# A change to a kernel

A Trainium2 kernel in Tile for eight cores. Each change is traced through the code before it is run; then its result is given, and at the end why.

## The inputs

From the reference program:

~~~python
D_MODEL = 1024
BATCH = 1
SEQ = 1024
DEPTH = 1
D_MIX = D_MODEL
EPS = 1e-6
NEG = -1e30
FORCE = 1e6
F_FLOOR = 1e-30
NSA_HEADS = 8
NSA_KV_GROUPS = 2
NSA_HD = 64
CMP_LEN = 32
CMP_STRIDE = 16
CMP_HID = 256
SEL_BLOCK = 64
SEL_TOPK = 16
SEL_QBLOCK = 32
WINDOW = 512
WIN_QBLOCK = 128
HG_HEADS = 4
HG_DK = 128
HG_DV = 128
HG_CHUNK = 64
D_FF = 2752
NSA_WIDTH = NSA_HEADS * NSA_HD
HG_WIDTH = HG_HEADS * HG_DV
KV_W = NSA_KV_GROUPS * NSA_HD
IN_SIZES = (NSA_WIDTH, KV_W, KV_W, KV_W, KV_W, KV_W, KV_W, NSA_HEADS * 3,
            HG_HEADS * HG_DK, HG_HEADS * HG_DK, HG_WIDTH, HG_WIDTH)
IN_COLS = sum(IN_SIZES)
IN_SPLITS = tuple(int(v) for v in np.cumsum(IN_SIZES)[:-1])
kernel_name = "hymba_nsa_hgrn2_macaron_alibi"
_drawn_inputs = setup_float32
def setup_float32(seed: int = 0) -> dict:
    key = jax.random.key(0)
    ks = jax.random.split(key, 20)
    nrm = lambda k, shape, s: jax.random.normal(k, shape, jnp.float32) * s
    gain = lambda k, shape: 1.0 + 0.02 * jax.random.normal(k, shape, jnp.float32)
    L = DEPTH
    return {
        "x": jax.random.normal(ks[0], (BATCH, SEQ, D_MODEL), jnp.float32),
        "ffn1_norm": gain(ks[1], (L, D_MODEL)),
        "ffn1_w_gu": nrm(ks[2], (L, D_MODEL, 2 * D_FF), D_MODEL ** -0.5),
        "ffn1_w_down": nrm(ks[3], (L, D_FF, D_MODEL), D_FF ** -0.5),
        "mix_norm": gain(ks[4], (L, D_MODEL)),
        "w_in": nrm(ks[5], (L, D_MODEL, IN_COLS), D_MODEL ** -0.5),
        "cmp_pos_k": nrm(ks[6], (L, CMP_LEN, NSA_HD), 0.02),
        "cmp_pos_v": nrm(ks[7], (L, CMP_LEN, NSA_HD), 0.02),
        "cmp_k_w1": nrm(ks[8], (L, CMP_LEN * NSA_HD, CMP_HID), (CMP_LEN * NSA_HD) ** -0.5),
        "cmp_k_w2": nrm(ks[9], (L, CMP_HID, NSA_HD), CMP_HID ** -0.5),
        "cmp_v_w1": nrm(ks[10], (L, CMP_LEN * NSA_HD, CMP_HID), (CMP_LEN * NSA_HD) ** -0.5),
        "cmp_v_w2": nrm(ks[11], (L, CMP_HID, NSA_HD), CMP_HID ** -0.5),
        "hgrn_lower_bound": nrm(ks[12], (L, HG_HEADS * HG_DK), 0.1),
        "hgrn_out_norm": gain(ks[13], (L, HG_DV)),
        "w_out": nrm(ks[14], (L, D_MIX, D_MODEL), D_MIX ** -0.5),
        "ffn2_norm": gain(ks[15], (L, D_MODEL)),
        "ffn2_w_gu": nrm(ks[16], (L, D_MODEL, 2 * D_FF), D_MODEL ** -0.5),
        "ffn2_w_down": nrm(ks[17], (L, D_FF, D_MODEL), D_FF ** -0.5),
        "final_norm": gain(ks[18], (D_MODEL,)),
    }
def setup_float32(seed=0):
    import zlib
    import numpy as np
    out = dict(_drawn_inputs(seed))
    spreads = {}
    factors = {'ffn1_norm': 5.719,
     'mix_norm': 4.62,
     'cmp_pos_k': 200.0,
     'cmp_pos_v': 200.0,
     'hgrn_out_norm': 19.886,
     'ffn2_norm': 21.707,
     'final_norm': 24.589}
    for name, (base, spread) in spreads.items():
        noise = np.random.default_rng([zlib.crc32(name.encode()), seed]).standard_normal(out[name].shape)
        drawn = base * np.exp(spread * noise) if base else spread * noise
        out[name] = __import__('jax').numpy.asarray(drawn.astype(out[name].dtype))
    for name, factor in factors.items():
        out[name] = (out[name] * factor).astype(out[name].dtype)
    return out
def setup_inputs():
    return {k: jnp.asarray(v).astype(jnp.bfloat16) for k, v in setup_float32(0).items()}
~~~

## The kernel

This version passes the check below. Parts that the changes do not touch are left out, as marked.

~~~python
import numpy as np
import ml_dtypes
import concourse.bass as bass
from concourse import mybir
from concourse.replica_groups import CoreAddress, get_cc_xor_peer_info, get_dma_mask_from_physical, logical_to_physical_core_id
F32 = mybir.dt.float32
BF = mybir.dt.bfloat16
U8 = mybir.dt.uint8
ACT = mybir.ActivationFunctionType
OP = mybir.AluOpType
AX = mybir.AxisListType
GROUPS = [list(range(8))]
D = 1024
FF = 2752
EPS = 1e-6
LOG_FLOOR = float(np.log(np.float32(1e-30)))
LEVELS = (64, 32, 16, 8, 4, 2, 1)
BIG = -1e30
AUG = 98
def input_shard_spec():
    return {"x": (None, ("core_a", "core_b"), None)}
def _bf(a):
    return np.ascontiguousarray(np.asarray(a, np.float32)).astype(ml_dtypes.bfloat16)
def _constants():
    i = np.arange(128)
    ident = np.eye(128)
# ... lines 27 to 51 left out
    for l, h in enumerate(LEVELS):
        lm[:, l] = (s // (2 * h) == t // (2 * h)) & (s % (2 * h) < h) & (t % (2 * h) >= h)
    lm[:, len(LEVELS)] = s == t
    return _bf(cb), _bf(aug), _bf(slope), flag, lm
def kernel(tc, ins, outs):
    nc = tc.nc
# ... lines 58 to 62 left out
    lm_d = nc.inline_tensor(lm_np, name="lmd")
    x, out = ins["x"], outs[0]
    w_in = ins["w_in"][0]
    with (
        tc.sbuf_pool(name="const", bufs=1) as cp,
        tc.sbuf_pool(name="w", bufs=8) as wp,
        tc.sbuf_pool(name="dn", bufs=3) as dp,
        tc.sbuf_pool(name="act", bufs=1) as ap,
        tc.sbuf_pool(name="tmp", bufs=2) as tp,
        tc.sbuf_pool(name="pt", bufs=6) as ptp,
        tc.psum_pool(name="mm", bufs=4) as pm,
        tc.psum_pool(name="big", bufs=2) as pb,
    ):
        pid = nc.sync.partition_id()
        half = pid % 2
        def after(inst, target, sync=True):
            cls = mybir.DependencyClass.Sync if sync else mybir.DependencyClass.NoSync
            tc.add_manual_dep(inst.ins, target.ins.name, mybir.DependencyInfo(cls, mybir.DependencyReason.DATA), reason="order")
            return inst
        def bank(name, dt=F32, cols=512, tag="mm"):
            return pm.tile([128, cols], dt, name=name, tag=tag, bufs=1 if tag == "hg" else 3)
        cb = cp.tile([128, 896], BF, name="cb")
        nc.sync.dma_start(out=cb[:, 0:128], in_=cb_d[:, 0:128])
        xr = [ap.tile([128, D], BF, name=f"xr{t}", tag=f"xr{t}") for t in range(2)]
        nc.sync.dma_start(out=xr[0][:], in_=x[0, bass.ds(half * 128, 128), :])
        nc.sync.dma_start(out=xr[1][:], in_=x[0, bass.ds(128 - half * 128, 128), :])
        ident2 = cp.tile([128, 128], BF, name="ident2")
        nc.vector.tensor_scalar(ident2[:], cb[:, 0:128], 2.0, None, OP.mult)
        identh = cp.tile([128, 128], BF, name="identh")
        nc.vector.tensor_scalar(identh[:], cb[:, 0:128], 0.5, None, OP.mult)
        ident, m_diag, m_win = cb[:, 0:128], cb[:, 128:256], cb[:, 256:384]
        m_cmp = cb[:, 384:896].rearrange("p (i c) -> p i c", c=64)
        gn = cp.tile([8, 128], BF, name="gn")
        nc.sync.dma_start(out=gn[:], in_=ins["ffn1_norm"][0].rearrange("(a b) -> a b", b=128))
        mhalf = cp.tile([128, 8], F32, name="mhalf")
        nc.gpsimd.memset(mhalf[:], -0.5)
        zeros = cp.tile([128, 128], F32, name="zeros")
        gps = bank("gps", BF, 1024)
        nc.tensor.transpose(gps[:, 0:8], gn[:], ident[0:8, 0:8])
        gT = cp.tile([128, 8], F32, name="gT")
        nc.vector.tensor_copy(gT[:], gps[:, 0:8])
        def rstd_of(ss, n, scale):
            v = tp.tile([128, 8], F32, name="rv", tag="rv")
            nc.vector.tensor_scalar(v[:, :n], ss, scale, EPS, OP.mult, OP.add)
            r = tp.tile([128, 8], F32, name="rr", tag="rr")
            nc.gpsimd.tensor_tensor(r[:, :n], v[:, :n], mhalf[:, :n], OP.pow)
            return r
        def norm_T(src, g_idx, dst, make_half=None, eps=EPS, gain=None):
            ss = tp.tile([128, 2], F32, name="ss", tag="ss")
            v = tp.tile([128, 2], F32, name="v", tag="v")
            for n in range(2):
                if make_half:
                    make_half(n)
                junk = tp.tile([128, 512], BF, name="junk", tag="junk")
                nc.scalar.activation(junk[:], src[:, n * 512:(n + 1) * 512], ACT.Square, accum_out=ss[:, n: n + 1])
                if n == 0:
                    nc.vector.tensor_scalar(v[:, 0:1], ss[:, 0:1], 1.0 / D, eps, OP.mult, OP.add)
                else:
                    nc.vector.scalar_tensor_tensor(v[:, 1:2], ss[:, 1:2], 1.0 / D, v[:, 0:1], OP.mult, OP.add)
            r = tp.tile([128, 1], F32, name="rn", tag="rn")
            nc.gpsimd.tensor_tensor(r[:], v[:, 1:2], mhalf[:, 0:1], OP.pow)
            if dst is None:
                return r
            xn = tp.tile([128, D], BF, name="xn", tag="xn")
            for j in range(2):
                sl = slice(j * 512, (j + 1) * 512)
                if gain is None:
                    last = nc.vector.tensor_scalar(xn[:, sl], src[:, sl], r[:, 0:1], None, OP.mult)
                else:
                    last = nc.vector.scalar_tensor_tensor(xn[:, sl], src[:, sl], r[:, 0:1], gain[:, sl], OP.mult, OP.mult)
            for j in range(2):
                ps = bank("trp", BF, 1024)
                for k in range(4):
                    nc.tensor.transpose(ps[:, k * 128:(k + 1) * 128], xn[:, (4 * j + k) * 128:(4 * j + k + 1) * 128], ident)
                if gain is not None:
                    (nc.vector.tensor_copy if j else nc.scalar.copy)(dst[:, 4 * j: 4 * j + 4, :], ps[:, 0:512].rearrange("p (k r) -> p k r", r=128))
                    continue
                nc.vector.tensor_tensor(
                    dst[:, 4 * j: 4 * j + 4, :],
                    ps[:, 0:512].rearrange("p (k r) -> p k r", r=128),
                    gT[:, g_idx * 8 + 4 * j: g_idx * 8 + 4 * j + 4].unsqueeze(2).broadcast_to([128, 4, 128]),
                    OP.mult,
                )
            return last
        FH = FF // 2
        CH = [256, 256, 512, 352]
        w_gu, w_down = ins["ffn1_w_gu"][0], ins["ffn1_w_down"][0]
        gu1, dn1 = [], []
        def load_gu1(c):
            pair = []
            for s in range(2):
                t = wp.tile([128, 8, 512], BF, name="wgu", tag="w")
                nc.sync.dma_start(out=t[:, :, : CH[c]], in_=w_gu[:, bass.ds(half * FH + (s * FF + sum(CH[:c])), CH[c])].rearrange("(k p) c -> p k c", p=128))
                pair.append(t)
            gu1.append(pair)
        def load_dn1(j):
            t = dp.tile([128, 4, D], BF, name="wdn", tag="dn")
            n = 4 if j < 2 else 2
            nc.sync.dma_start(out=t[:, :n, :], in_=w_down[bass.ds(half * FH + 512 * j, n * 128), :].rearrange("(k p) c -> p k c", p=128))
            if j == 2:
                nc.sync.dma_start(out=t[:96, 2, :], in_=w_down[bass.ds(half * FH + 1280, 96), :])
            dn1.append(t)
        load_gu1(0)
# ... lines 166 to 171 left out
        mgain = cp.tile([128, D], BF, name="mgain", tag="gain")
        nc.sync.dma_start(out=mgain[:], in_=ins["mix_norm"][:, :].broadcast_to([128, D]))
        xT = ap.tile([128, 8, 256], BF, name="xT", tag="pta2")
        for t in range(2):
            normed = norm_T(xr[t][:], 0, xT[:, :, t * 128:(t + 1) * 128])
        after(nc.gpsimd.memset(zeros[:], 0.0), normed)
        yo = pb.tile([128, D], F32, name="yo", tag="big")
        yp = pb.tile([128, D], F32, name="yp", tag="big")
        acts = ap.tile([128, 11, 256], BF, name="acts", tag="pta1")
        def down1(y, t, tile_):
            w = 96 if t == 10 else 128
            for n in range(2):
                nc.tensor.matmul(y[:, n * 512:(n + 1) * 512], acts[:w, t, tile_ * 128:(tile_ + 1) * 128],
                                 dn1[t // 4][:w, t % 4, n * 512:(n + 1) * 512], start=(t == 0), stop=(t == 10))
        def own_half(n, t0, t1):
            sl = slice(n * 512, (n + 1) * 512)
            for t in range(t0, t1):
                w = 96 if t == 10 else 128
                nc.tensor.matmul(yo[:, sl], acts[:w, t, 0:128], dn1[t // 4][:w, t % 4, sl], start=False, stop=False)
        for n in range(2):
            nc.tensor.matmul(yo[:, n * 512:(n + 1) * 512], ident2[:], xr[0][:, n * 512:(n + 1) * 512], start=True, stop=False)
        t = 0
        for c in range(4):
            for i in range((CH[c] + 127) // 128):
                w = min(128, CH[c] - 128 * i)
                ps = bank("gu")
                for s in range(2):
                    for k in range(8):
                        nc.tensor.matmul(ps[:w, s * 256:(s + 1) * 256], gu1[c][s][:, k, i * 128: i * 128 + w], xT[:, k, :], start=(k == 0), stop=(k == 7))
                sg = tp.tile([128, 512], F32, name="sg", tag="sg")
                nc.scalar.activation(sg[:w, 0:256], ps[:w, 0:256], ACT.Silu)
                nc.vector.tensor_tensor(acts[:w, t, :], sg[:w, 0:256], ps[:w, 256:512], OP.mult)
                if t > 0:
                    down1(yp, t - 1, 1)
# ... lines 206 to 209 left out
        ysend = ap.tile([128, D], BF, name="ysend", tag="ysend")
        yrecv = ap.tile([128, D], BF, name="yrecv", tag="yrecv")
        nc.vector.tensor_copy(ysend[:, 0:512], yp[:, 0:512])
        nc.scalar.copy(ysend[:, 512:1024], yp[:, 512:1024])
        with tc.collective(replica_groups=GROUPS, shared_outs=[yrecv[:]], sems=1, stream="pair") as cc:
            for arm in tc.SwitchCoreId([mybir.EngineType.Pool], n=128):
                peer = get_cc_xor_peer_info(arm.logical, 1, node_id_4=arm.node_id_4)
                cc.remote_dma(yrecv[:], ysend[:], remote_sem=cc.sems[0], pid=peer.peer_pid, routing_id=peer.peer_routing_id, dma_engine_mask=peer.peer_dma_mask)
            cc.wait_inc(cc.sems[0], 16, acquire=[yrecv[:]])
        own_half(0, 7, 11)
        own_half(1, 0, 11)
        mine = ap.tile([128, 8, 128], BF, name="mine", tag="mine")
        peer_in = []
        for n in range(2):
            sl = slice(n * 512, (n + 1) * 512)
            peer_in.append(nc.tensor.matmul(yo[:, sl], ident, yrecv[:, sl], start=False, stop=True))
        norm_T(yo, 1, mine, eps=4 * EPS, gain=mgain)
        h1hi = ap.tile([128, D], BF, name="h1hi")
        nc.scalar.copy(h1hi[:], yo[:])
        h1lo = ap.tile([128, D], BF, name="h1lo", tag="pta2")
        nc.vector.tensor_tensor(h1lo[:], yo[:], h1hi[:], OP.subtract)
        got_peer = peer_in[0]
        def cols(c0, n):
            return w_in[:, c0: c0 + n].rearrange("(k p) c -> p k c", p=128)
        wkv = wp.tile([128, 8, 512], BF, name="wkv", tag="w")
        for g in range(2):
            for j, c0 in enumerate((512, 640, 768, 1024)):
                nc.sync.dma_start(out=wkv[:, :, g * 256 + 64 * j: g * 256 + 64 * j + 64], in_=cols(c0 + 64 * g, 64))
        wq = wp.tile([128, 8, 512], BF, name="wq", tag="w")
        nc.sync.dma_start(out=wq[:], in_=cols(0, 512))
        wv = wp.tile([128, 8, 512], BF, name="wv", tag="w")
        for g in range(2):
            for j, c0 in enumerate((896, 1152)):
                nc.sync.dma_start(out=wv[:, :, g * 128 + 64 * j: g * 128 + 64 * j + 64], in_=cols(c0 + 64 * g, 64))
        nc.sync.dma_start(out=wv[:, :, 256:280], in_=cols(1280, 24))
        whq, whg, whf, whi = [wp.tile([128, 8, 512], BF, name="wh", tag="w") for _ in range(4)]
        nc.sync.dma_start(out=cb[:, 128:896], in_=cb_d[:, 128:896])
        w2 = cp.tile([128, 4, 64], BF, name="w2")
        posr = cp.tile([32, 128], BF, name="posr")
# ... lines 249 to 251 left out
        q_aug = ap.tile([128, 1024], BF, name="q_aug")
        after(nc.gpsimd.memset(q_aug[:], 0.0), normed)
        nc.sync.dma_start(out=q_aug[64:66, :], in_=slope_d[bass.ds(pid, 1)].rearrange("a b c -> (a b) c"))
        k_aug = [ap.tile([128, 64 if b == 0 else 1024], BF, name=f"k_aug{b}") for b in range(3)]
        for b in range(3):
            nc.sync.dma_start(out=k_aug[b][64:98, :], in_=aug_d[:, b, 0: k_aug[b].shape[1]])
        flag = cp.tile([128, 2, 7, 4], F32, name="flag")
        nc.sync.dma_start(out=flag[:].rearrange("p a j h -> p (a j h)"), in_=flag_d[bass.ds(pid, 1)].rearrange("a p c -> (a p) c"))
        lm = cp.tile([128, 8, 128], U8, name="lm")
        nc.sync.dma_start(out=lm[:], in_=lm_d[:, :, :])
        onorm = cp.tile([128, 128], BF, name="onorm")
# ... lines 263 to 265 left out
        w1 = [wp.tile([128, 16, 256], BF, name="w1", tag="w") for _ in range(2)]
        def load_w1(j, gate):
            nm = ("cmp_k_w1", "cmp_v_w1")[j]
            for u in range(2):
                p0 = 64 * (u ^ j)
                after(nc.sync.dma_start(out=w1[j][p0: p0 + 64], in_=ins[nm][0][u * 1024:(u + 1) * 1024, :].rearrange("(l d) c -> d l c", d=64)), gate)
        PF = 518
        pg = ap.tile([128, 2, 8, PF], BF, name="pg", tag="allr")
# ... lines 274 to 277 left out
        def proj_T(w, n=4):
            ps = bank("pj")
            for j in range(n):
                for k in range(8):
                    m = nc.tensor.matmul(ps[:, j * 128:(j + 1) * 128], w[:, k, j * 128:(j + 1) * 128], mine[:, k, :], start=(k == 0), stop=(k == 7))
                    if j == 0 and k == 0:
                        first = m
            return ps, first, m
        def proj_rows(w, m=512):
            ps = bank("pr")
            for k in range(8):
                mm = nc.tensor.matmul(ps[:, 0:m], mine[:, k, :], w[:, k, 0:m], start=(k == 0), stop=(k == 7))
                if k == 0:
                    first = mm
            return ps, first, mm
        def chain(fn, prev, *a):
            ps, first, last_ = fn(*a)
            if prev is not None:
                after(first, prev, sync=False)
            return ps, last_
        ps, pe = chain(proj_T, None, wkv)
        nc.vector.tensor_copy(pay[:, 0:4, 128:384], ps[:, 0:256].unsqueeze(1).broadcast_to([128, 4, 256]))
        nc.scalar.copy(pay[:, 4:8, 128:384], ps[:, 256:512].unsqueeze(1).broadcast_to([128, 4, 256]))
        ps, pe = chain(proj_rows, pe, wv, 280)
# ... lines 302 to 307 left out
        ps, pe = chain(proj_T, pe, wq)
        nc.vector.tensor_scalar(pay[0:64, 0::2, 0:128], ps[0:64, :].rearrange("p (a c) -> p a c", c=128), 0.125, None, OP.mult)
        nc.scalar.mul(pay[0:64, 1::2, 0:128], ps[64:128, :].rearrange("p (a c) -> p a c", c=128), 0.125)
        with tc.collective(replica_groups=GROUPS, shared_outs=[got], sems=1, stream="qkv") as cc:
            inc = cc.remote_dma_broadcast_einops(got, pay, remote_sem=cc.sems[0], rearrange="R P S F -> S P R F")
            cc.wait_inc(cc.sems[0], inc, acquire=[got])
        zq, pe = chain(proj_T, pe, whq)
        zg, pe = chain(proj_rows, pe, whg)
        zf, pe = chain(proj_T, pe, whf)
        zv, pe = chain(proj_rows, pe, whi)
        qs = ap.tile([128, 512], BF, name="qs")
        silus.append(nc.scalar.activation(qs[:], zq[:], ACT.Silu))
        gh = ap.tile([128, 4, 128], F32, name="gh")
        silus.append(nc.scalar.activation(gh[:].rearrange("p a b -> p (a b)"), zg[:], ACT.Silu))
        nc.gpsimd.tensor_tensor(gh[:], gh[:], onorm[:].unsqueeze(1).broadcast_to([128, 4, 128]), OP.mult)
        vo = ap.tile([128, 512], BF, name="vo")
        nc.vector.tensor_copy(vo[:], zv[:])
        lf = ap.tile([128, 512], F32, name="lf", tag="lf")
        ko = ap.tile([128, 512], BF, name="ko")
        e = tp.tile([128, 512], F32, name="e", tag="d")
# ... lines 328 to 332 left out
        after(first_exp, tab, sync=False)
# ... lines 334 to 338 left out
        bo = ap.tile([128, 512], F32, name="bo")
# ... lines 340 to 343 left out
        upay = ap.tile([128, 516], BF, name="upay")
        ke = ap.tile([128, 512], BF, name="ke")
# ... lines 346 to 350 left out
        keT = ap.tile([128, 512], BF, name="keT")
        ps = bank("t4", BF, 1024, "hg")
# ... lines 353 to 359 left out
        ugot = ap.tile([128, 8, 516], BF, name="ugot", tag="ugot")
        with tc.collective(replica_groups=GROUPS, shared_outs=[ugot[:]], sems=1, stream="u") as cc:
            inc = cc.remote_dma_broadcast_einops(ugot[:], upay[:], remote_sem=cc.sems[0], repeat="R p f -> S p R f")
            cc.wait_inc(cc.sems[0], inc, acquire=[ugot[:]])
        qb = ap.tile([128, 4, 128], BF, name="qb")
        nc.scalar.activation(qb[:].rearrange("p a b -> p (a b)"), bo[:], ACT.Exp)
        nc.vector.tensor_tensor(qb[:].rearrange("p a b -> p (a b)"), qb[:].rearrange("p a b -> p (a b)"), qs[:], OP.mult)
        stk = [ap.tile([128, 1040], BF, name=f"stk{j}", tag=("stk0", "pta1")[j]) for j in range(2)]
# ... lines 368 to 374 left out
        def blocks(t, p0=0):
            return t[p0: p0 + 64, 0:1024].rearrange("p (r c) -> p r c", c=128)
# ... lines 377 to 384 left out
        gates = ap.tile([128, 8, 3], F32, name="gates")
# ... lines 386 to 389 left out
        for j in range(2):
            t = dp.tile([128, 4, D], BF, name="wo", tag="dn")
            after(nc.sync.dma_start(out=t[:], in_=ins["w_out"][0][j * 512:(j + 1) * 512, :].rearrange("(k p) c -> p k c", p=128)), got_qkv)
            wo.append(t)
        hsum = tp.tile([128, 4, 64], F32, name="hsum", tag="sg")
        ones1 = cp.tile([1, 64], BF, name="ones1")
        after(nc.gpsimd.memset(ones1[:], 1.0), normed)
        vc1 = ap.tile([64, 65], BF, name="vc1")
        after(nc.gpsimd.memset(vc1[:], 1.0), normed)
        ptc = ap.tile([64, 1024], BF, name="ptc", tag="stk0")
        def cmp_hidden(s):
            hid = bank("hid")
            for hh in range(2):
                for l in range(16):
                    nc.tensor.matmul(hid[:, hh * 65:(hh + 1) * 65], w1[s][:, l, hh * 128: hh * 128 + 128],
                                     stk[s][:, l: l + 16 * 64 + 1: 16], start=(l == 0), stop=(l == 15))
            hid4 = hid[:, 0:130].rearrange("p (a c) -> p a c", c=65)
            hb = tp.tile([128, 2, 1], F32, name="hb", tag="hb")
            nc.vector.tensor_copy(hb[:], hid4[:, :, 64:65])
            nc.vector.tensor_tensor(hsum[:, 2 * s: 2 * s + 2, :], hid4[:, :, 0:64], hb[:].broadcast_to([128, 2, 64]), OP.add)
        def cmp_attend():
            hg4 = tp.tile([128, 4, 64], BF, name="hg4", tag="hg4")
            nc.scalar.activation(hg4[:], hsum[:], ACT.Gelu_apprx_tanh)
            kvp = bank("kvp")
            for hh in range(2):
                nc.tensor.matmul(kvp[0:64, 0:64], w2[:, hh, :], hg4[:, hh, :], start=(hh == 0), stop=(hh == 1))
            for hh in range(2):
                nc.tensor.matmul(kvp[0:64, 64:128], hg4[:, 2 + hh, :], w2[:, 2 + hh, :], start=(hh == 0), stop=(hh == 1))
            nc.vector.tensor_copy(k_aug[0][0:64, :], kvp[0:64, 0:64])
            nc.vector.tensor_copy(vc1[:, 0:64], kvp[0:64, 64:128])
            ps = bank("s1c")
            for i in range(8):
                nc.tensor.matmul(ps[:, i * 64:(i + 1) * 64], q_aug[0:66, i * 128:(i + 1) * 128], k_aug[0][0:66, :], start=True, stop=False)
                nc.tensor.matmul(ps[:, i * 64:(i + 1) * 64], ident, m_cmp[:, i, :], start=False, stop=True)
            mc = tp.tile([128, 8], F32, name="mc", tag="mc")
            nc.vector.tensor_reduce(mc[:], ps[:].rearrange("p (i c) -> p i c", c=64), AX.X, OP.max)
            nmc = tp.tile([128, 8], BF, name="nmc", tag="nmc")
            nc.vector.tensor_scalar(nmc[:], mc[:], -1e20, -1.0, OP.max, OP.mult)
            ps = bank("mtc", BF, 1024)
            for i in range(8):
                nc.tensor.transpose(ps[0:1, i * 128:(i + 1) * 128], nmc[:, i: i + 1], ident)
            mrow = tp.tile([1, 1024], BF, name="mrow", tag="mrow", bufs=1)
            nc.scalar.copy(mrow[:], ps[0:1, :])
            for n in range(2):
                ps = bank("s2c")
                sl = slice(n * 512, (n + 1) * 512)
                nc.tensor.matmul(ps[0:64, :], k_aug[0][0:66, :], q_aug[0:66, sl], start=True, stop=False)
                nc.tensor.matmul(ps[0:64, :], ones1[:], mrow[:, sl], start=False, stop=False)
                for j in range(4):
                    nc.tensor.matmul(ps[0:64, j * 128:(j + 1) * 128], m_cmp[:, 4 * n + j, :], ident, start=False, stop=(j == 3))
                nc.scalar.activation(ptc[:, sl], ps[0:64, :], ACT.Exp)
        mx = ap.tile([128, 8, 2], F32, name="mx")
        nmx = ap.tile([128, 8, 2], BF, name="nmx")
        opay = ap.tile([128, 8, 64], BF, name="opay")
        def lo_of(b, i):
            return 0 if b == 1 else max(0, i - 4)
        def attend(ip):
            i0 = 2 * ip
            for i in (i0, i0 + 1):
                qi = q_aug[0:66, i * 128:(i + 1) * 128]
                for b in (1, 2):
                    lo = lo_of(b, i)
                    n = (i + 1 - lo) * 128
                    ps = pb.tile([128, 1024], F32, name="s1", tag="big")
                    for c0 in range(0, n, 512):
                        c1 = min(n, c0 + 512)
                        tail = c1 == n
                        win = b == 2 and i >= 4 and c0 == 0
                        nc.tensor.matmul(ps[:, c0:c1], qi, k_aug[b][0:66, lo * 128 + c0: lo * 128 + c1], start=True, stop=not (tail or win))
                        if win:
                            nc.tensor.matmul(ps[:, 0:128], ident, m_win, start=False, stop=not tail)
                        if tail:
                            nc.tensor.matmul(ps[:, n - 128:n], ident, m_diag, start=False, stop=True)
                    nc.vector.tensor_reduce(mx[:, i, b - 1: b], ps[:, 0:n], AX.X, OP.max)
            ii = slice(i0, i0 + 2)
            nc.vector.tensor_scalar(nmx[:, ii], mx[:, ii], -1e20, -1.0, OP.max, OP.mult)
            ps = bank("mt", BF, 1024)
            for j in range(2):
                nc.tensor.transpose(ps[0:2, j * 128:(j + 1) * 128], nmx[:, i0 + j, :], ident)
            nc.vector.tensor_copy(q_aug[96:98, i0 * 128: i0 * 128 + 256], ps[0:2, 0:256])
            yield
            pt = {}
            for i in (i0, i0 + 1):
                qi = q_aug[0:AUG, i * 128:(i + 1) * 128]
                for b in (1, 2):
                    lo = lo_of(b, i)
                    t = ptp.tile([128, 1024], BF, name="pt", tag="pt")
                    for k0 in range(lo, i + 1, 4):
                        k1 = min(i + 1, k0 + 4)
                        ps = bank("s2")
                        for kt in range(k0, k1):
                            o = ps[:, (kt - k0) * 128:(kt - k0 + 1) * 128]
                            extra = m_diag if kt == i else m_win if (b == 2 and kt == i - 4) else None
                            nc.tensor.matmul(o, k_aug[b][0:AUG, kt * 128:(kt + 1) * 128], qi, start=True, stop=extra is None)
                            if extra is not None:
                                nc.tensor.matmul(o, extra, ident, start=False, stop=True)
                        nc.scalar.activation(t[:, (k0 - lo) * 128:(k1 - lo) * 128], ps[:, 0:(k1 - k0) * 128], ACT.Exp)
                    pt[b, i] = t
            yield
            ps = bank("pvo")
            for j, i in enumerate((i0, i0 + 1)):
                c0 = 195 * j
                nc.tensor.matmul(ps[:, c0: c0 + 65], ptc[:, i * 128:(i + 1) * 128], vc1[:], start=True, stop=True)
                for b in (1, 2):
                    lo = lo_of(b, i)
                    for kt in range(lo, i + 1):
                        nc.tensor.matmul(ps[:, c0 + b * 65: c0 + b * 65 + 65], pt[b, i][:, (kt - lo) * 128:(kt - lo + 1) * 128],
                                         got[:, kt, 384 + 65 * (b - 1): 449 + 65 * (b - 1)], start=(kt == lo), stop=(kt == i))
            p4 = ps[:, 0:390].rearrange("p (a b d) -> p a b d", b=3, d=65)
            f = tp.tile([128, 2, 3], F32, name="f", tag="f")
# ... lines 500 to 502 left out
            oa = tp.tile([128, 2, 3, 64], F32, name="oa", tag="oa")
# ... lines 504 to 507 left out
        atb = ap.tile([128, 4, 128], BF, name="atb")
        after(nc.gpsimd.memset(atb[:], 0.0), normed)
        def level(l):
            aps = bank("aps", tag="hg")
            a3 = aps[:].rearrange("p (c t) -> p c t", t=128)
            if l < len(LEVELS):
                h = LEVELS[l]
                b4 = bo[:].rearrange("p (n two h) -> p n two h", two=2, h=h)
                d = tp.tile([128, 512], F32, name="d", tag="d")
                d4 = d[:].rearrange("p (n two h) -> p n two h", two=2, h=h)
                ref = b4[:, :, 0, h - 1: h].broadcast_to([128, 256 // h, h])
                nc.gpsimd.tensor_tensor(d4[:, :, 1, :], b4[:, :, 1, :], ref, OP.subtract)
                nc.gpsimd.tensor_tensor(d4[:, :, 0, :], ref, b4[:, :, 0, :], OP.subtract)
                z = tp.tile([128, 512], BF, name="z", tag="z")
                nc.scalar.activation(z[:], d[:], ACT.Exp)
                z4 = z[:].rearrange("p (n two h) -> p n two h", two=2, h=h)
                q4 = qs[:].rearrange("p (n two h) -> p n two h", two=2, h=h)
                k4 = ko[:].rearrange("p (n two h) -> p n two h", two=2, h=h)
                nc.vector.tensor_tensor(z4[:, :, 1, :], z4[:, :, 1, :], q4[:, :, 1, :], OP.mult)
                nc.vector.tensor_tensor(z4[:, :, 0, :], z4[:, :, 0, :], k4[:, :, 0, :], OP.mult)
                lhs, rhs = z, z
            else:
                lhs, rhs = ko, qs
            for c in range(4):
                sl = slice(c * 128, c * 128 + 128)
                nc.tensor.matmul(aps[:, sl], lhs[:, sl], rhs[:, sl], start=True, stop=True)
            if l < 2:
                h = LEVELS[l]
                for s0 in range(0, 128, 2 * h):
                    nc.vector.tensor_copy(atb[s0: s0 + h, :, s0 + h: s0 + 2 * h], a3[s0: s0 + h, :, s0 + h: s0 + 2 * h])
            else:
                nc.vector.copy_predicated(atb[:], lm[:, l, :].unsqueeze(1).broadcast_to([128, 4, 128]), a3)
        def states():
            wj = tp.tile([128, 7, 4], F32, name="wj", tag="wj")
            ej = tp.tile([128, 7, 4], F32, name="ej", tag="ej")
            got_u = nc.gpsimd.tensor_tensor(ej[:], ugot[:, 0:7, 512:516], flag[:, 0], OP.mult)
            nc.gpsimd.tensor_tensor(ej[:], ej[:], flag[:, 1], OP.add)
            nc.gpsimd.memset(wj[:, 6, :], 1.0)
            for j in range(5, -1, -1):
                nc.gpsimd.tensor_tensor(wj[:, j, :], wj[:, j + 1, :], ej[:, j + 1, :], OP.mult)
            nc.gpsimd.tensor_tensor(wj[:], wj[:], flag[:, 0], OP.mult)
            qw = []
            for j in range(7):
                if j % 2 == 0:
                    qt = ap.tile([128, 2, 4, 128], BF, name=f"qw{j}", tag=("xr1", "yrecv", "ysend", "qw6")[j // 2])
                nc.gpsimd.tensor_tensor(qt[:, j % 2], qb[:], wj[:, j, :].unsqueeze(2).broadcast_to([128, 4, 128]), OP.mult)
                qw.append(qt[:, j % 2])
            return got_u, qw
        mixT = ap.tile([128, 8, 128], BF, name="mixT", tag="xr0")
        def mix_T(src, k0):
            ps = bank("mtp", BF, 1024)
            for k in range(4):
                nc.tensor.transpose(ps[:, k * 128:(k + 1) * 128], src[:, k * 128:(k + 1) * 128], ident)
            return nc.vector.tensor_copy(mixT[:, k0: k0 + 4, :], ps[:, 0:512].rearrange("p (k r) -> p k r", r=128))
        def hgrn_out():
            ops = bank("ops", tag="hg")
            for c in range(4):
                sl = slice(c * 128, c * 128 + 128)
                nc.tensor.matmul(ops[:, sl], atb[:, c, :], vo[:, sl], start=True, stop=False)
                for j in range(7):
                    nc.tensor.matmul(ops[:, sl], qw[j][:, c, :], ugot[:, j, sl], start=False, stop=(j == 6))
            oss = tp.tile([128, 4], F32, name="oss", tag="oss")
            for c in range(4):
                osq = tp.tile([128, 128], BF, name="osq", tag="osq")
                nc.scalar.activation(osq[:], ops[:, c * 128:(c + 1) * 128], ACT.Square, accum_out=oss[:, c: c + 1])
            rs = rstd_of(oss[:], 4, 1.0 / 128)
            nc.gpsimd.tensor_tensor(gh[:], gh[:], rs[:, 0:4].unsqueeze(2).broadcast_to([128, 4, 128]), OP.mult)
            mixh = ap.tile([128, 512], BF, name="mixh")
            nc.vector.tensor_tensor(mixh[:].rearrange("p (c t) -> p c t", t=128), ops[:].rearrange("p (c t) -> p c t", t=128), gh[:], OP.mult)
            return mixh
        def qk_max(ip):
            next(steps[ip])
        def probs(ip):
            next(steps[ip])
        def values(ip):
            next(steps[ip], None)
        steps = [attend(ip) for ip in range(4)]
        qk_max(3)
        cmp_hidden(0)
        level(0)
        cmp_hidden(1)
        qk_max(2)
        cmp_attend()
        level(1)
        level(2)
        probs(3)
        qk_max(1)
        qk_max(0)
        level(3)
        values(3)
        level(4)
        got_u, qw = states()
        level(5)
        probs(2)
        level(6)
        values(2)
        level(7)
        probs(1)
        mixh = hgrn_out()
        values(1)
        probs(0)
        values(0)
        mix_T(mixh, 4)
        nc.scalar.preload_act_table(ACT.Silu)
        ogot = ap.tile([128, 8, 64], BF, name="ogot")
        with tc.collective(replica_groups=GROUPS, shared_outs=[ogot[:]], sems=1, stream="o") as cc:
            inc = cc.remote_dma_broadcast_einops(ogot[:], opay[:], remote_sem=cc.sems[0], rearrange="R P S F -> S P R F")
            cc.wait_inc(cc.sems[0], inc, acquire=[ogot[:]])
        ym = pb.tile([128, D], F32, name="ym", tag="big")
        def out_proj(k0, first):
            for n in range(2):
                for k in range(k0, k0 + 4):
                    nc.tensor.matmul(ym[:, n * 512:(n + 1) * 512], mixT[:, k, :], wo[k // 4][:, k % 4, n * 512:(n + 1) * 512],
                                     start=False, stop=(not first and k == k0 + 3))
        for n in range(2):
            for part in (h1hi, h1lo):
                nc.tensor.matmul(ym[:, n * 512:(n + 1) * 512], identh[:], part[:, n * 512:(n + 1) * 512], start=(part is h1hi), stop=False)
        out_proj(4, True)
        got_o = mix_T(ogot[:].rearrange("p r d -> p (r d)"), 0)
        out_proj(0, False)
        h2 = ap.tile([128, D], F32, name="h2", tag="pta2")
        NB = 6
        BW = [512, 512, 512, 512, 512, 192]
        def ffn_loads(w_gu, w_down):
            gu, dn = [], []
            for b in range(NB):
                pair = []
                gate = got_u if b < 3 else got_o
                for s in range(2):
                    t = wp.tile([128, 8, 512], BF, name="wgu", tag="w")
                    c0 = s * FF + b * 512
                    after(nc.sync.dma_start(out=t[:, :, : BW[b]], in_=w_gu[:, c0: c0 + BW[b]].rearrange("(k p) c -> p k c", p=128)), gate)
                    pair.append(t)
                gu.append(pair)
                t = dp.tile([128, 4, D], BF, name="wdn", tag="dn")
                nfull = BW[b] // 128
                gate = got_u if b < 1 else got_o
                after(nc.sync.dma_start(out=t[:, :nfull, :], in_=w_down[b * 512: b * 512 + nfull * 128, :].rearrange("(k p) c -> p k c", p=128)), gate)
                if BW[b] % 128:
                    after(nc.sync.dma_start(out=t[:64, nfull, :], in_=w_down[b * 512 + nfull * 128:, :]), gate)
                dn.append(t)
            return gu, dn
        def ffn(hT, loads):
            gu, dn = loads
            y = pb.tile([128, D], F32, name="y", tag="big")
            for b in range(NB):
                widths = [min(128, BW[b] - 128 * i) for i in range((BW[b] + 127) // 128)]
                ps = []
                for s in range(2):
                    p = bank("gu", tag=("mm", "hg")[s])
                    for i, w in enumerate(widths):
                        for k in range(8):
                            nc.tensor.matmul(p[:w, i * 128:(i + 1) * 128], gu[b][s][:, k, i * 128: i * 128 + w], hT[:, k, :], start=(k == 0), stop=(k == 7))
                    ps.append(p)
                a = tp.tile([128, 4, 128], BF, name="a", tag="a")
                sg = tp.tile([128, 512], F32, name="sg", tag="sg")
                spans = [(128, 0, 512)] if BW[b] == 512 else [(128, 0, 128), (64, 128, 256)]
                for np_, c0, c1 in spans:
                    nc.scalar.activation(sg[:np_, c0:c1], ps[0][:np_, c0:c1], ACT.Silu)
                    nc.vector.tensor_tensor(a[:].rearrange("p i r -> p (i r)")[:np_, c0:c1], sg[:np_, c0:c1], ps[1][:np_, c0:c1], OP.mult)
                order = [(i, n) for i in range(len(widths)) for n in range(2)] if b < NB - 2 else [(i, n) for n in range(2) for i in range(len(widths))]
                for i, n in order:
                        w = widths[i]
                        nc.tensor.matmul(y[:, n * 512:(n + 1) * 512], a[:w, i, :], dn[b][:w, i, n * 512:(n + 1) * 512],
                                         start=(b == 0 and i == 0), stop=(b == NB - 1 and i == len(widths) - 1))
            return y
        fgain = cp.tile([128, D], BF, name="fgain", tag="gain")
        after(nc.sync.dma_start(out=fgain[:], in_=ins["ffn2_norm"][:, :].broadcast_to([128, D])), got_u)
        hT2 = ap.tile([128, 8, 128], BF, name="hT2", tag="mine")
        normed2 = norm_T(ym, 2, hT2, gain=fgain)
        nc.vector.tensor_copy(h2[:], ym[:])
        y2 = ffn(hT2, ffn_loads(ins["ffn2_w_gu"][0], ins["ffn2_w_down"][0]))
        fnorm = cp.tile([128, D], BF, name="fnorm", tag="gain")
        after(nc.sync.dma_start(out=fnorm[:], in_=ins["final_norm"][:].unsqueeze(0).broadcast_to([128, D])), normed2)
        h3 = ap.tile([128, D], F32, name="h3", tag="ugot")
        def h3_half(n):
            sl = slice(n * 512, (n + 1) * 512)
            nc.vector.scalar_tensor_tensor(h3[:, sl], y2[:, sl], 0.5, h2[:, sl], OP.mult, OP.add)
        r = norm_T(h3, 2, None, h3_half)
        nc.vector.tensor_tensor(h3[:], h3[:], fnorm[:], OP.mult)
        res = ap.tile([128, D], BF, name="res", tag="ysend")
        nc.vector.tensor_scalar(res[:], h3[:], r[:, 0:1], None, OP.mult)
        allr = ap.tile([128, 8, D], BF, name="allr", tag="allr")
        after(nc.gpsimd.memset(allr[:], 0.0), normed2)
        with tc.collective(replica_groups=GROUPS, shared_outs=[allr[:]], sems=8, stream="fin") as cc:
            for arm in tc.SwitchCoreId([mybir.EngineType.Pool], n=128):
                rank = arm.logical % 8
                src_p = logical_to_physical_core_id(arm.logical, arm.node_id_4)
                dst_p = logical_to_physical_core_id(arm.logical - rank, arm.node_id_4)
                dst = CoreAddress.from_physical(dst_p)
                cc.remote_dma(allr[:, rank, :], res[:], remote_sem=cc.sems[rank], pid=dst.pnc, routing_id=dst.rid, dma_engine_mask=get_dma_mask_from_physical(src_p, dst_p))
                if rank == 0:
                    for s in range(8):
                        sp = logical_to_physical_core_id(arm.logical + s, arm.node_id_4)
                        cc.wait_inc(cc.sems[s], get_dma_mask_from_physical(sp, dst_p).bit_count(), acquire=[allr[:, s, :]])
        for s in range(8):
            nc.sync.dma_start(out=out[0, s * 128:(s + 1) * 128, :], in_=allr[:, s, :])
~~~

## The check

Each version is built for the chip and then run in the instruction-level simulator with its race detector on. The run must end, and the outputs must be finite and agree with the reference within bounds. A version can fail by a data race, a semaphore race, a deadlock, NaN or inf, wrong values, a read of memory that it has not written, or a refusal by the build. The simulator fills memory that was never written with NaN and refuses most reads of bytes that still belong to an earlier tile. Tile gives a tile its slot at its first write; tiles of one tag take their slots in the order in which the code first writes them, while other ready work may be reordered; a deadlock over slots is found when the kernel is built.

## Change 1, to the kernel above

~~~diff
--- before.py
+++ after.py
@@ -73,8 +73,6 @@
         tc.psum_pool(name="mm", bufs=4) as pm,
         tc.psum_pool(name="big", bufs=2) as pb,
     ):
-        pid = nc.sync.partition_id()
-        half = pid % 2
         def after(inst, target, sync=True):
             cls = mybir.DependencyClass.Sync if sync else mybir.DependencyClass.NoSync
             tc.add_manual_dep(inst.ins, target.ins.name, mybir.DependencyInfo(cls, mybir.DependencyReason.DATA), reason="order")
@@ -83,31 +81,31 @@
             return pm.tile([128, cols], dt, name=name, tag=tag, bufs=1 if tag == "hg" else 3)
         cb = cp.tile([128, 896], BF, name="cb")
         nc.sync.dma_start(out=cb[:, 0:128], in_=cb_d[:, 0:128])
-        xr = [ap.tile([128, D], BF, name=f"xr{t}", tag=f"xr{t}") for t in range(2)]
-        nc.sync.dma_start(out=xr[0][:], in_=x[0, bass.ds(half * 128, 128), :])
-        nc.sync.dma_start(out=xr[1][:], in_=x[0, bass.ds(128 - half * 128, 128), :])
+        xs = [ap.tile([128, D], BF, name=f"xs{t}", tag=f"xs{t}") for t in range(2)]
+        for t in range(2):
+            nc.sync.dma_start(out=xs[t][:], in_=x[0, t * 128:(t + 1) * 128, :])
+        gain1 = ap.tile([128, D], BF, name="gain1", tag="ugot")
+        nc.scalar.dma_start(out=gain1[:], in_=ins["ffn1_norm"][:, :].broadcast_to([128, D]))
+        pid = nc.sync.partition_id()
+        half = pid % 2
+        vhalf = nc.vector.partition_id() % 2
+        shalf = nc.scalar.partition_id() % 2
         ident2 = cp.tile([128, 128], BF, name="ident2")
         nc.vector.tensor_scalar(ident2[:], cb[:, 0:128], 2.0, None, OP.mult)
         identh = cp.tile([128, 128], BF, name="identh")
         nc.vector.tensor_scalar(identh[:], cb[:, 0:128], 0.5, None, OP.mult)
         ident, m_diag, m_win = cb[:, 0:128], cb[:, 128:256], cb[:, 256:384]
         m_cmp = cb[:, 384:896].rearrange("p (i c) -> p i c", c=64)
-        gn = cp.tile([8, 128], BF, name="gn")
-        nc.sync.dma_start(out=gn[:], in_=ins["ffn1_norm"][0].rearrange("(a b) -> a b", b=128))
         mhalf = cp.tile([128, 8], F32, name="mhalf")
         nc.gpsimd.memset(mhalf[:], -0.5)
         zeros = cp.tile([128, 128], F32, name="zeros")
-        gps = bank("gps", BF, 1024)
-        nc.tensor.transpose(gps[:, 0:8], gn[:], ident[0:8, 0:8])
-        gT = cp.tile([128, 8], F32, name="gT")
-        nc.vector.tensor_copy(gT[:], gps[:, 0:8])
         def rstd_of(ss, n, scale):
             v = tp.tile([128, 8], F32, name="rv", tag="rv")
             nc.vector.tensor_scalar(v[:, :n], ss, scale, EPS, OP.mult, OP.add)
             r = tp.tile([128, 8], F32, name="rr", tag="rr")
             nc.gpsimd.tensor_tensor(r[:, :n], v[:, :n], mhalf[:, :n], OP.pow)
             return r
-        def norm_T(src, g_idx, dst, make_half=None, eps=EPS, gain=None):
+        def norm_T(src, dst, gain, make_half=None, eps=EPS):
             ss = tp.tile([128, 2], F32, name="ss", tag="ss")
             v = tp.tile([128, 2], F32, name="v", tag="v")
             for n in range(2):
@@ -126,23 +124,12 @@
             xn = tp.tile([128, D], BF, name="xn", tag="xn")
             for j in range(2):
                 sl = slice(j * 512, (j + 1) * 512)
-                if gain is None:
-                    last = nc.vector.tensor_scalar(xn[:, sl], src[:, sl], r[:, 0:1], None, OP.mult)
-                else:
-                    last = nc.vector.scalar_tensor_tensor(xn[:, sl], src[:, sl], r[:, 0:1], gain[:, sl], OP.mult, OP.mult)
+                last = nc.vector.scalar_tensor_tensor(xn[:, sl], src[:, sl], r[:, 0:1], gain[:, sl], OP.mult, OP.mult)
             for j in range(2):
                 ps = bank("trp", BF, 1024)
                 for k in range(4):
                     nc.tensor.transpose(ps[:, k * 128:(k + 1) * 128], xn[:, (4 * j + k) * 128:(4 * j + k + 1) * 128], ident)
-                if gain is not None:
-                    (nc.vector.tensor_copy if j else nc.scalar.copy)(dst[:, 4 * j: 4 * j + 4, :], ps[:, 0:512].rearrange("p (k r) -> p k r", r=128))
-                    continue
-                nc.vector.tensor_tensor(
-                    dst[:, 4 * j: 4 * j + 4, :],
-                    ps[:, 0:512].rearrange("p (k r) -> p k r", r=128),
-                    gT[:, g_idx * 8 + 4 * j: g_idx * 8 + 4 * j + 4].unsqueeze(2).broadcast_to([128, 4, 128]),
-                    OP.mult,
-                )
+                (nc.vector.tensor_copy if j else nc.scalar.copy)(dst(j) if callable(dst) else dst[:, 4 * j: 4 * j + 4, :], ps[:, 0:512].rearrange("p (k r) -> p k r", r=128))
             return last
         FH = FF // 2
         CH = [256, 256, 512, 352]
@@ -173,7 +160,12 @@
         nc.sync.dma_start(out=mgain[:], in_=ins["mix_norm"][:, :].broadcast_to([128, D]))
         xT = ap.tile([128, 8, 256], BF, name="xT", tag="pta2")
         for t in range(2):
-            normed = norm_T(xr[t][:], 0, xT[:, :, t * 128:(t + 1) * 128])
+            def block(j, t=t):
+                h = vhalf if j else shalf
+                return xT[:, 4 * j: 4 * j + 4, bass.ds(h * 128 if t == 0 else 128 - h * 128, 128)]
+            normed = norm_T(xs[t][:], block, gain1)
+        xr = ap.tile([128, D], BF, name="xr", tag="xr")
+        nc.sync.dma_start(out=xr[:], in_=x[0, bass.ds(half * 128, 128), :])
         after(nc.gpsimd.memset(zeros[:], 0.0), normed)
         yo = pb.tile([128, D], F32, name="yo", tag="big")
         yp = pb.tile([128, D], F32, name="yp", tag="big")
@@ -189,7 +181,7 @@
                 w = 96 if t == 10 else 128
                 nc.tensor.matmul(yo[:, sl], acts[:w, t, 0:128], dn1[t // 4][:w, t % 4, sl], start=False, stop=False)
         for n in range(2):
-            nc.tensor.matmul(yo[:, n * 512:(n + 1) * 512], ident2[:], xr[0][:, n * 512:(n + 1) * 512], start=True, stop=False)
+            nc.tensor.matmul(yo[:, n * 512:(n + 1) * 512], ident2[:], xr[:, n * 512:(n + 1) * 512], start=True, stop=False)
         t = 0
         for c in range(4):
             for i in range((CH[c] + 127) // 128):
@@ -223,7 +215,7 @@
         for n in range(2):
             sl = slice(n * 512, (n + 1) * 512)
             peer_in.append(nc.tensor.matmul(yo[:, sl], ident, yrecv[:, sl], start=False, stop=True))
-        norm_T(yo, 1, mine, eps=4 * EPS, gain=mgain)
+        norm_T(yo, mine, mgain, eps=4 * EPS)
         h1hi = ap.tile([128, D], BF, name="h1hi")
         nc.scalar.copy(h1hi[:], yo[:])
         h1lo = ap.tile([128, D], BF, name="h1lo", tag="pta2")
@@ -549,11 +541,11 @@
             qw = []
             for j in range(7):
                 if j % 2 == 0:
-                    qt = ap.tile([128, 2, 4, 128], BF, name=f"qw{j}", tag=("xr1", "yrecv", "ysend", "qw6")[j // 2])
+                    qt = ap.tile([128, 2, 4, 128], BF, name=f"qw{j}", tag=("xs1", "yrecv", "ysend", "xr")[j // 2])
                 nc.gpsimd.tensor_tensor(qt[:, j % 2], qb[:], wj[:, j, :].unsqueeze(2).broadcast_to([128, 4, 128]), OP.mult)
                 qw.append(qt[:, j % 2])
             return got_u, qw
-        mixT = ap.tile([128, 8, 128], BF, name="mixT", tag="xr0")
+        mixT = ap.tile([128, 8, 128], BF, name="mixT", tag="xs0")
         def mix_T(src, k0):
             ps = bank("mtp", BF, 1024)
             for k in range(4):
@@ -584,28 +576,28 @@
         steps = [attend(ip) for ip in range(4)]
         qk_max(3)
         cmp_hidden(0)
+        probs(3)
+        qk_max(2)
+        cmp_hidden(1)
         level(0)
-        cmp_hidden(1)
-        qk_max(2)
+        level(1)
+        qk_max(1)
         cmp_attend()
-        level(1)
         level(2)
-        probs(3)
-        qk_max(1)
+        level(3)
+        probs(2)
+        values(3)
+        got_u, qw = states()
         qk_max(0)
-        level(3)
-        values(3)
         level(4)
-        got_u, qw = states()
         level(5)
-        probs(2)
+        values(2)
         level(6)
-        values(2)
         level(7)
         probs(1)
         mixh = hgrn_out()
+        probs(0)
         values(1)
-        probs(0)
         values(0)
         mix_T(mixh, 4)
         nc.scalar.preload_act_table(ACT.Silu)
@@ -665,16 +657,25 @@
                 for np_, c0, c1 in spans:
                     nc.scalar.activation(sg[:np_, c0:c1], ps[0][:np_, c0:c1], ACT.Silu)
                     nc.vector.tensor_tensor(a[:].rearrange("p i r -> p (i r)")[:np_, c0:c1], sg[:np_, c0:c1], ps[1][:np_, c0:c1], OP.mult)
-                order = [(i, n) for i in range(len(widths)) for n in range(2)] if b < NB - 2 else [(i, n) for n in range(2) for i in range(len(widths))]
-                for i, n in order:
-                        w = widths[i]
+                def down(n, b=b, a=a, widths=widths):
+                    for i, w in enumerate(widths):
                         nc.tensor.matmul(y[:, n * 512:(n + 1) * 512], a[:w, i, :], dn[b][:w, i, n * 512:(n + 1) * 512],
                                          start=(b == 0 and i == 0), stop=(b == NB - 1 and i == len(widths) - 1))
+                if b < NB - 2:
+                    down(0)
+                    down(1)
+                elif b == NB - 2:
+                    down(0)
+                    later = down
+                else:
+                    down(0)
+                    later(1)
+                    down(1)
             return y
         fgain = cp.tile([128, D], BF, name="fgain", tag="gain")
         after(nc.sync.dma_start(out=fgain[:], in_=ins["ffn2_norm"][:, :].broadcast_to([128, D])), got_u)
         hT2 = ap.tile([128, 8, 128], BF, name="hT2", tag="mine")
-        normed2 = norm_T(ym, 2, hT2, gain=fgain)
+        normed2 = norm_T(ym, hT2, fgain)
         nc.vector.tensor_copy(h2[:], ym[:])
         y2 = ffn(hT2, ffn_loads(ins["ffn2_w_gu"][0], ins["ffn2_w_down"][0]))
         fnorm = cp.tile([128, D], BF, name="fnorm", tag="gain")
@@ -683,10 +684,15 @@
         def h3_half(n):
             sl = slice(n * 512, (n + 1) * 512)
             nc.vector.scalar_tensor_tensor(h3[:, sl], y2[:, sl], 0.5, h2[:, sl], OP.mult, OP.add)
-        r = norm_T(h3, 2, None, h3_half)
-        nc.vector.tensor_tensor(h3[:], h3[:], fnorm[:], OP.mult)
+        r = norm_T(h3, None, None, h3_half)
+        hf = ap.tile([128, D], F32, name="hf", tag="pta1")
         res = ap.tile([128, D], BF, name="res", tag="ysend")
-        nc.vector.tensor_scalar(res[:], h3[:], r[:, 0:1], None, OP.mult)
+        for n in range(2):
+            sl = slice(n * 512, (n + 1) * 512)
+            nc.vector.tensor_tensor(hf[:, sl], h3[:, sl], fnorm[:, sl], OP.mult)
+        for n in range(2):
+            sl = slice(n * 512, (n + 1) * 512)
+            nc.vector.tensor_scalar(res[:, sl], hf[:, sl], r[:, 0:1], None, OP.mult)
         allr = ap.tile([128, 8, D], BF, name="allr", tag="allr")
         after(nc.gpsimd.memset(allr[:], 0.0), normed2)
         with tc.collective(replica_groups=GROUPS, shared_outs=[allr[:]], sems=8, stream="fin") as cc:
@@ -695,10 +701,12 @@
                 src_p = logical_to_physical_core_id(arm.logical, arm.node_id_4)
                 dst_p = logical_to_physical_core_id(arm.logical - rank, arm.node_id_4)
                 dst = CoreAddress.from_physical(dst_p)
-                cc.remote_dma(allr[:, rank, :], res[:], remote_sem=cc.sems[rank], pid=dst.pnc, routing_id=dst.rid, dma_engine_mask=get_dma_mask_from_physical(src_p, dst_p))
+                if rank > 0:
+                    cc.remote_dma(allr[:, rank, :], res[:], remote_sem=cc.sems[rank], pid=dst.pnc, routing_id=dst.rid, dma_engine_mask=get_dma_mask_from_physical(src_p, dst_p))
                 if rank == 0:
-                    for s in range(8):
+                    for s in range(1, 8):
                         sp = logical_to_physical_core_id(arm.logical + s, arm.node_id_4)
                         cc.wait_inc(cc.sems[s], get_dma_mask_from_physical(sp, dst_p).bit_count(), acquire=[allr[:, s, :]])
-        for s in range(8):
+        nc.sync.dma_start(out=out[0, 0:128, :], in_=res[:])
+        for s in range(1, 8):
             nc.sync.dma_start(out=out[0, s * 128:(s + 1) * 128, :], in_=allr[:, s, :])
~~~

### Trace

1. Hunks in order.
- `pid`/`half` move below the first loads; `vhalf` and `shalf` are new.
- `xr[0..1]` become `xs[0..1]`, loaded at static rows; `gain1` [128,1024] BF is added on tag `ugot`; `gn`, `gps` and `gT` go.
- `norm_T` loses `g_idx` and always takes a gain row; `dst` may be callable.
- `xT` is written through a register offset. A new `xr` is loaded on tag `xr`.
- The residual matmul reads `xr`; the mixer call gets new arguments.
- The qw tags become `xs1, yrecv, ysend, xr`; `mixT` moves to `xs0`.
- The schedule of `qk_max/probs/values/level` is reordered, which touches tags `pt` (6), `mm` (3), `hg` (1) and `big` (2).
- The down order in `ffn` changes (`later`).
- The tail gains `hf` on `pta1` and splits the products into halves.
- The final collective skips rank 0, and row block 0 goes out from `res`.

2. Front. Does every column of `xT` get written? For half=0, t=0 gives offset 0 and t=1 gives 128. For half=1 they give 128 and 0. k groups j=0 and j=1 go through ScalarE with `shalf` and VectorE with `vhalf`, each a value of its own engine. Both give pid % 2, so all 8×256 columns are written. The own block lands at columns 0:128, which `acts[:w, t, 0:128]` expects. The copies read bf16 PSUM and write bf16 SBUF, and the PSUM page allows a read of any dtype. Closed by `128 - h * 128`.

3. Does `gain1` hold the right numbers? `xn = src * r * gain1` along columns, then a transpose, equals the old per-partition `gT` multiply apart from bf16 rounding. Its DMA writes all 1024 columns before the first `scalar_tensor_tensor`. Tag `ugot` is sized by `ugot` (8·516·2 = 8256 bytes), and `gain1` takes 2048. Its last reader is the second norm, well before the broadcast fills `ugot`.

4. Names. `xr` is loaded from `x[0, bass.ds(half * 128, 128), :]`, the same rows as the old `xr[0]`. Its readers are the two `ident2` matmuls. The fourth qw tile then takes tag `xr` (2·4·128·2 = 2048 bytes, equal size). Three tags `xs0, xs1, xr` replace `xr0, xr1, qw6`, so space does not grow there. All three `norm_T` calls agree with the new signature; the `dst is None` call returns before it uses `gain`.

5. The reordered schedule, generator by generator. For ip=3 the order is qk_max, probs, values; ip=2, 1 and 0 likewise keep their three steps in sequence. `values(3)` reads `ptc`, written in `cmp_attend()`, which precedes it. `hgrn_out` needs `qw` from `states()` and `atb` after level 7; both precede it. Levels 0 to 7 still run in ascending order. Data order holds.

6. Is the `pt` pool deep enough for the new order? `tc.sbuf_pool(name="pt", bufs=6)` and `ptp.tile(..., tag="pt")` give six slots. One `probs(ip)` makes one tile per (i, b): four tiles. Each is read by the `pvo` matmuls of `values(ip)`, so it cannot be released before them.
- Before: `probs(3)` (4 tiles), then `values(3)`, then `probs(2)`. At most four had to be held.
- After: `probs(3)`, `probs(2)`, `values(3)`. Eight tiles are written before the code of `values(3)`.
Slots: tiles 1 to 4 are (i=6,b=1), (6,2), (7,1), (7,2). Tiles 5 and 6 are (4,1) and (4,2). Tile 7, (5,1), needs the slot of tile 1; tile 8, (5,2), needs that of tile 2. Both are freed only by `values(3)`. Can `values(3)` be scheduled ahead as other ready work? That depends on the bank its `pvo` takes.

7. Bank order. `bank("s2")` and `bank("pvo")` both use tag `mm` with `bufs=3`, and first writes on a tag follow code order. The s2 tiles of `probs(2)`, with `for k0 in range(lo, i + 1, 4)`:
- (4,1): lo=0, k0=0,4: two banks. (4,2): lo=0, two banks. Their exps go to pt tiles 5 and 6, which have slots, so these four banks drain.
- (5,1): lo=0, k0=0,4: two banks, A and B.
- (5,2): lo=max(0,1)=1, k0=1,5: two banks, C and D.
- Then `pvo` of `values(3)`.
A, B and C can be filled by matmuls in the three `mm` slots. D needs one of them back. A is released after `nc.scalar.activation(t[:, ...], ps[...], ACT.Exp)` into pt tile 7, which has no slot. B's exp goes to the same tile 7, and C's to tile 8, so none of the three drains.

8. Closing the loop: exp of A waits for the slot of pt tile 1; tile 1 waits for the `pvo` matmuls of `values(3)` for i=6; `pvo` may be first written only after D on the same tag; D waits for A, B or C; those wait for pt tiles 7 and 8. Could something break it? The `bufs` argument is fixed by `bank`, and the `hg` bank is another tag. Tiles 1 to 4 have no other way to end early, because `pt[b, i][:, ...]` is read as lhsT in `pvo`. The left-out lines of `attend` follow those reads and cannot release a tile earlier. The cycle stands on every order that keeps first writes per tag in code order.

9. The later pair: `probs(1)`, then `probs(0)` before `values(1)`. Again eight tiles for six slots. For ip=0, i=0 and 1 take one s2 bank per tile, so the two blocked tiles (1,1) and (1,2) hold two banks and the third can go to `pvo`. There `values(1)` can advance. So this place alone need not lock; the one in step 7 differs by having four blocked banks.

10. `ffn`: at b=5, `later(1)` reads `a` and `dn` of b=4 while b=5 holds its own: two `a` tiles of two, two `dn` tiles of three. Half n=1 still starts at b=0 and stops at b=5, in order 4 then 5. The two halves of `y` occupy different banks. Closes.

11. Tail. `hf` takes 4096 bytes in tag `pta1`, which `acts` already sizes at 11·256·2 = 5632; its earlier tenant `stk[1]` is last read in `cmp_hidden(1)`. `res` is written in both halves before its send and its store. Waits cover sems 1 to 7 and increments come from ranks 1 to 7, so sem 0 has neither. Rows 0:128 now come from core 0's own `res`, which is its block.

12. Weighing: the front, norms, `ffn` and tail hold on the printed lines. The only fault found is the slot cycle between `pt` (six) and `mm` (three) at `probs(2)` before `values(3)`. It involves no timing, and a slot cycle is found when the kernel is built, so it would come before any value is computed. Forecast: deadlock over slots.

Verdict before the run: it deadlocks (chance of passing: 4 in 100).

### Result

The version deadlocked.

~~~text
concourse.bass_interp.DeadlockException: Deadlock detected!
Tile pt_1306 (needed by I-1312, InstActivation from kernel.py::478) is waiting for a slot of tag 'pt' (without tag= or offset=, a tile's tag is its name) of pool 'pt' (bufs=6); all of that tag's slots are held by pt_1038, pt_1051, pt_1063, pt_1077, pt_1283, pt_1294.
Tile s2_1326 (needed by I-1327, InstMatmult from kernel.py::475) is waiting for a slot of tag 'mm' of pool 'mm' (bufs=3); all of that tag's slots are held by s2_1307, s2_1313, s2_1319.
If the tiles on a line above must be live at the same time, raise bufs= for their tag or give some of them another tag.
Core 0, ins I-1325, InstActivation from kernel.py::478 deadlocked waiting for instruction I-1312, InstActivation from kernel.py::478 to start in instruction I-1325
Core 0, ins I-1328, InstMatmult from kernel.py::477 deadlocked waiting for instruction I-1327, InstMatmult from kernel.py::475 to start in instruction I-1328
Core 0, ins I-1329, InstActivation from kernel.py::478 deadlocked waiting for instruction I-1328, InstMatmult from kernel.py::477 to complete in instruction I-1329
Core 0, ins I-1329, InstActivation from kernel.py::478 deadlocked waiting for instruction I-1312, InstActivation from kernel.py::478 to start in instruction I-1329
Core 0, ins I-1331, InstMatmult from kernel.py::484 deadlocked waiting for instruction I-1327, InstMatmult from kernel.py::475 to start in instruction I-1331
Core 0, ins I-1332, InstMatmult from kernel.py::488 deadlocked waiting for instruction I-1331, InstMatmult from kernel.py::484 to start in instruction I-1332
Core 0, ins I-1332, InstMatmult from kernel.py::488 deadlocked waiting for instruction I-1327, InstMatmult from kernel.py::475 to start in instruction I-1332
Core 0, ins I-1333, InstMatmult from kernel.py::488 deadlocked waiting for instruction I-1331, InstMatmult from kernel.py::484 to start in instruction I-1333
[cut]
~~~

## Trying a fix

Steps 6 to 8 found it: `pt_1306` is tile 7, waiting behind six held `pt` slots; `s2_1326` is D, and `s2_1307`, `s2_1313`, `s2_1319` are A, B, C. The tail is cut. Putting `values(3)` before `probs(2)` gives `pvo` its bank first, without more SBUF.

~~~diff
--- before.py
+++ after.py
@@ -586,6 +586,6 @@
         level(2)
         level(3)
+        values(3)
         probs(2)
-        values(3)
         got_u, qw = states()
         qk_max(0)
~~~

The `pvo` of `values(3)` now precedes every `s2` bank of `probs(2)`, so tiles 1 to 4 can be released and at most four tiles must be held there. `probs(0)` before `values(1)` still writes eight tiles, but its two blocked ones hold one bank each and leave the third to `pvo`. No tile grows. What remains is a second fault hidden behind the build, chiefly in the register-offset writes of `xT` or the final collective without a send from rank 0. Chance of passing: 83 in 100.

The patched version was refused by the build.

~~~text
ValueError: After the barrier signal I-2196 (kernel.py:698), a core can reach the end of the program without waiting for the barrier (by arm 4 of any switch_core_id). On that path, issue one of the tc.collective's transfers or signals, or call its wait_entry_barrier.
~~~

### A second try, on top of the first

The first fault is gone: no slot is named any more, and a refusal that it hid now shows. The barrier signal I-2196 belongs to the last collective. The change put `if rank > 0:` round `cc.remote_dma`, its only transfer, so the arms with rank 0 issue none, and `cc.wait_inc` only declares a count. Their cores can reach the end without having waited for the barrier. Arm 4 is likely such an arm, since nothing printed equates an arm's number with `arm.logical`. No other collective skips its transfer in an arm. Every arm needs a transfer, so the guard goes, and `range(1, 8)` over the waits becomes `range(8)`, because sem 0 gains a count again. The store of rows 0:128 from `res` stays.

~~~diff
--- before.py
+++ after.py
@@ -702,8 +702,7 @@
                 dst_p = logical_to_physical_core_id(arm.logical - rank, arm.node_id_4)
                 dst = CoreAddress.from_physical(dst_p)
-                if rank > 0:
-                    cc.remote_dma(allr[:, rank, :], res[:], remote_sem=cc.sems[rank], pid=dst.pnc, routing_id=dst.rid, dma_engine_mask=get_dma_mask_from_physical(src_p, dst_p))
+                cc.remote_dma(allr[:, rank, :], res[:], remote_sem=cc.sems[rank], pid=dst.pnc, routing_id=dst.rid, dma_engine_mask=get_dma_mask_from_physical(src_p, dst_p))
                 if rank == 0:
-                    for s in range(1, 8):
+                    for s in range(8):
                         sp = logical_to_physical_core_id(arm.logical + s, arm.node_id_4)
                         cc.wait_inc(cc.sems[s], get_dma_mask_from_physical(sp, dst_p).bit_count(), acquire=[allr[:, s, :]])
~~~

Each of the eight arms sends again, so every path waits for the barrier, and each of the eight sems has one sender and one announced count, as in the version that passed. Sem 0 is waited for at the kernel's end even though no store reads `allr[:, 0, :]`. Both that send and the store only read `res`. The remaining risk is a race or wrong value at the front, which no run has reached; the trace found none there. Chance of passing: 87 in 100.

The patched version passed the check.

The passing run confirms both edits together, though not on a chip. The first edit was also built alone: the slot deadlock was no longer reported, and the barrier refusal took its place. The second edit was never tried alone. They cure both faults and give up two parts of the change: `probs(2)` ahead of `values(3)`, and rank 0's skipped send. "Every arm needs a transfer" is false: the message also accepts a signal or a call of `wait_entry_barrier`, so a call in the rank 0 arm was another place to mend. "Each of the eight arms" is also loose: the switch is written with `n=128`, and it is the arms of all eight ranks that send again.

## Why change 1 failed

For `pt` and `mm`, the rule given with the check decides: tiles of one tag are first written in code order. A consumer that would free one tag's slots can therefore be shut out by earlier tiles of another tag. The older kernel ran `values(3)` before `probs(2)`, so four tiles sufficed.

For the last collective, the first try's message gives the rule: after the barrier signal, every path must issue one of the collective's transfers or signals, or call its `wait_entry_barrier`. A `cc.wait_inc` only announces a count and executes nothing by default, so it does not serve as that wait. The older kernel met the rule because `cc.remote_dma` stood outside any test of `rank`; core 0 sent its own block too.

On a chip. The build stops while the instructions are being ordered, so no program exists and nothing reaches a chip.

The trace in hindsight. Steps 6 to 8 decided the deadlock. Two statements elsewhere are false. Step 4 speaks of three `norm_T` calls, but the code has four call sites (`xs[t]`, `yo`, `ym` and `h3`), and all four fit the new signature. Step 12 says that the tail holds, but its collective breaks the barrier rule in the rank 0 arms. Step 11 had matched the counts of the sems rightly but had not asked how a core without a send waits for the collective's barrier; the first try's run showed that gap.

Step 8 leaned on left-out lines of `attend`, but rightly: they follow the `pvo` reads and cannot release a tile earlier. Step 9 is borne out, since the patched version keeps `probs(0)` before `values(1)` and passes. It also keeps the front, the `ffn` order, `hf` and the store of rows 0:128 from `res`, so steps 2, 3 and 10 and those parts of step 11 agree with the run.

To carry over. When a reordering puts a second producer call before the first call's consumer, count the tiles both hold against `bufs`. Then count the PSUM banks left undrained behind the blocked writes, when the consumer needs a bank of that same tag. When a transfer is taken out of one arm of a collective, match its counts and also check that this arm still waits for the barrier.
